# A change to a kernel

A Trainium2 kernel in raw Bass. Each change is traced through the code before it is run; then its result is given, and at the end why.

## The inputs

From the reference program:

~~~python
D_MODEL = 1024
BATCH = 1
SEQ = 1024
DEPTH = 1
EPS = 1e-6
POOL_WINDOWS = (2, 4, 8, 16)
POOL_GROUP = D_MODEL // 8
POOL_WIDTH = len(POOL_WINDOWS) * POOL_GROUP
DIL_PAIRS = ((128, 1), (512, 4), (2048, 16))
DIL_HEADS_PER_GROUP = 4
DIL_HEADS = len(DIL_PAIRS) * DIL_HEADS_PER_GROUP
DIL_HEAD_DIM = 64
DIL_QKV_WIDTH = DIL_HEADS * DIL_HEAD_DIM
DIL_OUT_WIDTH = DIL_HEADS_PER_GROUP * DIL_HEAD_DIM
REL_BUCKETS = 32
REL_MAX_DIST = 2048
SB_HEADS = 4
SB_HEAD_DIM = 128
SB_WIDTH = SB_HEADS * SB_HEAD_DIM
SB_BLOCK = 128
S5_WIDTH = D_MODEL // 2
S5_CH = 16
S5_GROUPS = S5_WIDTH // S5_CH
S5_STATE = 64
FFN_HIDDEN = ((8 * D_MODEL + 3 * 256 - 1) // (3 * 256)) * 256
N_BRANCHES = 4
IN_WIDTH = POOL_WIDTH + 3 * DIL_QKV_WIDTH + 3 * SB_WIDTH + S5_WIDTH
BRANCH_WIDTHS = (POOL_WIDTH, DIL_OUT_WIDTH, SB_WIDTH, S5_WIDTH)
BRANCH_WIDTH = sum(BRANCH_WIDTHS)
DN_HEAD_DIM = 128
DN_WIDTH = D_MODEL // 2
DN_HEADS = DN_WIDTH // DN_HEAD_DIM
SHORT_CONV = 4
GLA_VAL_DIM = 128
def setup_inputs(seed=0):
    out = dict(first_inputs(seed))
    for name, value in second_inputs(seed + 1).items():
        if name != "x":
            out[name + "_2"] = value
    return out
def setup_inputs(seed=0):
    import zlib
    import numpy as np
    out = dict(_drawn_inputs(seed))
    spreads = {}
    factors = {'pool_scale': 3.018,
     's5_a_re': 200.0,
     's5_a_im': 62.72,
     's5_log_dt': 64.0,
     's5_b_re': 64.0,
     's5_b_im': 64.0,
     's5_c_re': 64.0,
     's5_c_im': 64.0,
     'ffn_norm_g': 2.955}
    for name, (base, spread) in spreads.items():
        noise = np.random.default_rng([zlib.crc32(name.encode()), seed]).standard_normal(out[name].shape)
        drawn = base * np.exp(spread * noise) if base else spread * noise
        out[name] = jnp.asarray(drawn.astype(out[name].dtype))
    for name, factor in factors.items():
        out[name] = (out[name] * factor).astype(out[name].dtype)
    return out
~~~

## The kernel

This version passes the check below. Parts that the changes do not touch are left out, as marked.

~~~python
import math
import numpy as np
import concourse.bass as bass
from concourse import mybir
from concourse.alu_op_type import AluOpType as ALU
F32 = mybir.dt.float32
F32R = mybir.dt.float32r
I32 = mybir.dt.int32
ACT = mybir.ActivationFunctionType
AXX = mybir.AxisListType.X
T = 1024
NEG = -1.0e30
# ... lines 13 to 70 left out
PROJ = [("small", 28)]
# ... lines 72 to 80 left out
        for ft in fts:
            plan.append((name, ft, k0, kt))
    def merge(b, kt, beside=()):
        for ft in range(9):
# ... lines 85 to 95 left out
    tiles("w_in", range(34, 38), 8)
# ... lines 97 to 99 left out
    tiles("w_in", range(0, 4), 8)
    merge(0, 4)
    tiles("w_in", [4, 5], 8)
    for g in range(3):
        tiles("w_in", [10 + 2 * g, 11 + 2 * g, 16 + 2 * g, 17 + 2 * g] + ([6 + 2 * g, 7 + 2 * g] if g < 2 else []), 8)
# ... lines 105 to 107 left out
        tiles("w_in", [22 + h, 26 + h, 30 + h], 8)
# ... lines 109 to 137 left out
def used_part(i):
    if i + 2 < len(PLAN) and PLAN[i + 2][0].endswith("_s34"):
        return slice(4, 8)
    return slice(0, PLAN[i][3])
TB = 4 * T
SHARED = {
# ... lines 144 to 146 left out
    "pe_turned": "s5_ut s5_wt s5_yt yd_t dil_vT sb_vT abt_t tok kt_t gl_kT",
# ... lines 148 to 164 left out
    "seven_act": "sv_p1 sv_p5 t_hi",
    "seven_dve": "sv_u2 sv_u3 sv_c11 sv_c21 sv_c12 t_lo",
    "dil_pe": "dil_s dil_t dil_o",
# ... lines 168 to 175 stand in the diff
    "prep_act": "pp_ex pp_e1 pp_e2 pp_tm pp_ec",
    "prep_dve": "pp_ye pp_lb pp_d pp_m pp_at pp_l pp_z pp_qx",
    "chunk_pe": "rc_k rc_v rc_s rc_o",
# ... lines 179 to 185 left out
class Signals:
# ... lines 187 to 199 left out
    def give(self, kind, *which):
        return self.count(kind, which, 1)
    def land(self, kind, *which):
        return self.count(kind, which, 16)
    def at(self, kind, which):
        return SEMAPHORE.get(kind, kind), self.value[kind, which] if self.written else 0
class Counted:
    def then_inc(self, *a):
        return self
# ... lines 209 to 214 left out
    def dma_start(self, *a, **k):
        return self
    def matmul(self, *a, **k):
        return self
# ... lines 219 to 226 left out
    def scalar_tensor_tensor(self, *a, **k):
        return self
    def tensor_copy(self, *a, **k):
        return self
# ... lines 231 to 240 left out
class Engine:
    def __init__(self, e, signals, own):
        self.e, self.signals, self.own, self.n, self.past, self.products = e, signals, own, 0, {}, 0
    def wait_ge(self, kind, *which):
        if (kind, which) == (self.own, (0,)):
            return
        name, value = self.signals.at(kind, which)
        if value > self.past.get(name, 0):
            self.e.wait_ge(self.signals.sems[name], value)
            self.past[name] = value
# ... lines 251 to 256 left out
    def next_product(self, name, ft, k0=0):
# ... lines 258 to 272 left out
    def of(self, name):
        return self.aps[self.place[name]]
def build(nc, A, out, scr, spill, bsc, hid):
    from contextlib import ExitStack
    ctx = ExitStack()
    with ctx:
        sig = Signals(lambda kind: ctx.enter_context(nc.semaphore(kind)))
        give, land = sig.give, sig.land
# ... lines 281 to 285 left out
        def tile(name, addr, dt=F32):
            return mem(name, addr, [128, T], dt)
# ... lines 288 to 290 left out
        psum = Pairs(pairs)
        bank = Pairs(banks)
# ... lines 293 to 297 left out
        comb = mem("comb", base + 2496, [128, 64])
# ... lines 299 to 309 left out
        heap = base0 + 16 * TB
        y_at = heap + 8 * TB
        work_at = heap + 16 * TB
        Y = [mem("yhi", y_at, [128, 4, T], F32R), mem("ylo", y_at + 4 * TB, [128, 4, T], F32R)]
        merged = mem("merged", heap, [128, 8, T])
# ... lines 315 to 328 left out
        def weights_hi(act, i):
            ks = used_part(i)
# ... lines 331 to 333 left out
            act.e.copy(whis[place(i)][:, ks, :], raws[i % RING][:, ks, :]).then_inc(*give("w_hi", i))
        def weights_lo(dve, i):
            ks = used_part(i)
            dve.wait_ge("w_hi", i)
            dve.e.tensor_tensor(wlos[place(i)][:, ks, :], raws[i % RING][:, ks, :],
                                whis[place(i)][:, ks, :].bitcast(F32), ALU.subtract).then_inc(*give("w_lo", i))
        def begin_sp(sp, name, ft, k0=0):
# ... lines 341 to 344 left out
        def begin_act(act, name, ft, k0=0):
# ... lines 346 to 349 left out
        def begin_dve(dve, name, ft, k0=0):
            i = dve.next_product(name, ft, k0)
            if 1 <= i and i + 2 < len(PLAN):
                weights_lo(dve, i + 2)
            return i
        dense = [0, 1, 2]
# ... lines 356 to 359 left out
        def half_steps(pe, i, ps, xs, hf, order=None, done=True, signal=None):
            s, kt = place(i), PLAN[i][3]
            pe.wait_ge("w_lo", i)
            for at, k in enumerate(order or range(kt)):
                hi, lo, ready = xs[k]
# ... lines 365 to 370 left out
        def product_steps(pe, ring, name, ft, xs, *until, k0=0, order=None):
            i = pe.next_product(name, ft, k0)
            s, kt = i % RING, PLAN[i][3]
            assert kt == len(xs)
            ps = psum.take(pe, ring, i, *until)
            pe.wait_ge("w_lo", i)
            ins = None
            for at, k in enumerate(order or range(kt)):
                hi, lo, ready = xs[k]
                pe.wait_ge(*ready)
                for n, (w, x) in enumerate(((whis, hi), (whis, lo), (wlos, hi))):
                    for h in range(2):
                        ins = pe.e.matmul(ps[:, h * 512:(h + 1) * 512], w[s][:, k, :], x[:, h * 512:(h + 1) * 512],
                                          start=(at == 0 and n == 0), stop=(at == kt - 1 and n == 2))
                if at == kt - 1:
                    ins.then_inc(*give("prod", i))
                yield
        def product(*args, **kw):
            for _ in product_steps(*args, **kw):
                pass
# ... lines 391 to 406 left out
        def hi_of(act, dst, src, *signal):
            act.e.copy(dst, src).then_inc(*give(*signal))
        def lo_of(dve, dst, src, hi, *signal):
            dve.e.tensor_tensor(dst, src, hi.bitcast(F32), ALU.subtract).then_inc(*give(*signal))
# ... lines 411 to 423 left out
        def input_sp(sp):
            sp.e.dma_start(V, A["vecs"]).then_inc(*land("c_vecs"))
            for k in range(8):
                sp.e.dma_start(X[:, k, half[0]], A["xT"][:, k, half[0]]).then_inc(*land(f"lane{k}", "x"))
            load_weights(sp, 0)
            load_weights(sp, 1)
            for k in range(8):
                sp.e.dma_start(X[:, k, half[1]], A["xT"][:, k, half[1]]).then_inc(*land(f"away{k}", "x", 1))
# ... lines 432 to 443 left out
        def input_pe(pe):
# ... lines 445 to 450 left out
            first = [opened(pe, ring, "w_in", 34 + n, ("s5_u", n)) for n in range(2)]
# ... lines 452 to 466 left out
        def input_act(act):
            act.e.preload_act_table_set("natural_log_exp_and_others")
            def square(k, hf):
                act.wait_ge(f"away{k}", "x", 1) if hf else act.wait_ge(f"lane{k}", "x")
# ... lines 471 to 530 left out
        XNH = [(XH[0][:, k, :], XH[1][:, k, :], (("xn_lo", k, 0), ("xn_lo", k, 1))) for k in range(8)]
        XN = [(hi, lo, ready[1]) for hi, lo, ready in XNH]
# ... lines 533 to 546 left out
        dt_, mag, th, t1, t2, t3, co, si, cr, ci, tau, t4, nr, ni = W16
# ... lines 548 to 564 left out
        def s5_powers(dve):
# ... lines 566 to 620 left out
            dve.e.reciprocal(t1, t1).then_inc(*dve.step())
# ... lines 622 to 685 left out
        def slot_events(slot, begin_late, end_late):
            at = 0
            for name, n in SLOTS:
                first, last = at, at + n
                at = last
# ... lines 691 to 693 left out
            first = first if slot != "cl" else -1
# ... lines 695 to 725 left out
        def beside_sp(sp, slot):
            for kind, p in slot_events(slot, 0, 0):
# ... lines 728 to 730 left out
                elif name == "w_gate" and p < len(BESIDE) - 1:
                    sp.wait_ge("gate", ft // 8, ft % 8)
                    sp.e.dma_start(spill[:, 18 + ft, :], g_early).then_inc(*land("gate_out", ft // 8, ft % 8))
# ... lines 734 to 901 left out
        def s5_dve(dve):
# ... lines 903 to 905 left out
            for hf in range(2):
# ... lines 907 to 919 left out
                dve.e.scalar_tensor_tensor(flat4(y), flat4(y), -1.0, flat4(cltmp), ALU.mult, ALU.subtract).then_inc(*give("s5_cl", hf))
            dve.wait_ge("s5_cl", 1)
            dve.wait_ge("bsc")
            for hf in range(2):
# ... lines 924 to 936 left out
                dve.e.tensor_tensor(wr, wr, wt, ALU.subtract).then_inc(*give("s5_w", hf, 0))
# ... lines 938 to 964 left out
                ts(Q, P, MAGIC, MAGIC, ALU.add, ALU.subtract)
                dve.wait_ge(*dve.last)
                dve.e.tensor_tensor(Q, P, Q, ALU.subtract).then_inc(*give("s5_turn", hf, 0))
                dve.wait_ge("s5_turn", hf, 0)
                ts(P, P, 0.25, None, ALU.add)
                ts(R, P, MAGIC, MAGIC, ALU.add, ALU.subtract)
                dve.wait_ge(*dve.last)
                dve.e.tensor_tensor(R, P, R, ALU.subtract).then_inc(*give("s5_turn", hf, 1))
# ... lines 973 to 984 left out
                tt(Q, Q, R, ALU.subtract)
# ... lines 986 to 997 left out
                dve.e.tensor_tensor(H[0][:, :, 1:128], v8(P)[:, :, 0:127], v8(R)[:, :, 0:127], ALU.subtract).then_inc(*give("s5_h", hf, 0))
# ... lines 999 to 1006 left out
            for f in range(4):
                dve.wait_ge("gx_hi", f)
                lo_of(dve, Y[1][:, f, :], U[:, f, :], Y[0][:, f, :], "gx_lo", f)
# ... lines 1010 to 1018 left out
                dve.e.tensor_tensor(U[:, f, :], U[:, f, :], sgl[f % 2], ALU.mult).then_inc(*give("glu", f))
            for f in range(4):
                dve.wait_ge("ys5_hi", f)
                lo_of(dve, Y[1][:, f, :], U[:, f, :], Y[0][:, f, :], "ys5_lo", f)
        def cond_tiles(at):
            return [tile("adr", at + n * TB) for n in range(3)], [tile("ada", at + (3 + n) * TB) for n in range(2)]
        COND = {0: cond_tiles(work_at), 2: cond_tiles(work_at), 4: cond_tiles(work_at + 2 * TB + 8448)}
        def cond_sp(sp, j0):
            adr, _ = COND[j0]
            def load(i):
                j, k = j0 + i // 8, i % 8
                if i >= 3:
                    sp.wait_ge("ada", j0, i - 3)
                sp.e.dma_start(adr[i % 3], A["w_ada"][k, :, j * T:(j + 1) * T]).then_inc(*land(f"adr{i % 3}", j0, i))
# ... lines 1033 to 1041 left out
        def cond_dve(dve, j0):
            adr, ada = COND[j0]
# ... lines 1044 to 1064 left out
        def cond_pe(pe, j0):
            _, ada = COND[j0]
# ... lines 1067 to 1084 left out
        def merge_pe(pe, b, ys, branch=None, beside=iter(())):
            def gate(ft):
                if (b, ft) not in EARLY:
                    product(pe, dense, "w_gate", b * 8 + ft, XN, ("gate", b, ft))
            if b != 3:
                gate(0)
            for ft in range(8):
# ... lines 1092 to 1096 left out
                product(pe, dense, f"w_br{b}", ft, ys, ("merged", 3, ft) if b == 3 else ("br", b, ft))
# ... lines 1098 to 1101 left out
        def merge_act(act, b, clear, branch=None, done=None):
            def gate(ft):
# ... lines 1104 to 1110 left out
                if ft - 2 >= (1 if b == 3 else 0):
                    act.wait_ge("merged", b, ft - 2)
# ... lines 1113 to 1125 left out
        def merge_dve(dve, b, branch=None, beside=iter(()), done=None):
# ... lines 1127 to 1131 left out
            for ft in range(8):
# ... lines 1133 to 1141 left out
                if b == 3:
                    dve.e.tensor_tensor(merged[:, ft, :], psum.of(i), g, ALU.mult).then_inc(*give("merged", b, ft))
                else:
# ... lines 1145 to 1150 stand in the diff
                if done:
                    done(dve, ft)
            for _ in beside:
                pass
        def merge_sp(sp, b, clear, branch=None, beside=iter(())):
            def gate(ft):
                if (b, ft) not in EARLY:
                    begin_sp(sp, "w_gate", b * 8 + ft)
                elif (b, ft) not in RESIDENT:
                    if ft - 2 >= (1 if b == 3 else 0):
                        sp.wait_ge("merged", b, ft - 2)
# ... lines 1162 to 1164 left out
                    sp.e.dma_start(gate_buffer(b, ft), spill[:, 18 + 8 * b + ft, :]).then_inc(*land(f"gate_in{ft % 2}", b, ft))
# ... lines 1166 to 1178 left out
        def early_pe(pe, ring, gates):
            for b, ft in gates:
                yield from product_steps(pe, ring, "w_gate", 8 * b + ft, XN, ("gate_raw" if (b, ft) in RAW else "gate", b, ft))
# ... lines 1182 to 1198 left out
        def early_sp(sp, gates, into):
            for b, ft in gates:
# ... lines 1201 to 1203 left out
                if (b, ft) not in RESIDENT:
                    sp.wait_ge("gate_raw" if (b, ft) in RAW else "gate", b, ft)
                    sp.e.dma_start(spill[:, 18 + 8 * b + ft, :], into).then_inc(*land("gate_out", b, ft))
        PADW = 16
        cnt = mem("cnt", work_at, [128, 64])
        pw = mem("pw", work_at + 256, [128, 4, 128])
        psets = [[mem("pool", work_at + 2304 + (3 * a + b) * 4160, [128, PADW + T]) for b in range(3)] for a in range(2)]
        pool_top = work_at + 2304 + 6 * 4160
# ... lines 1212 to 1219 left out
        def pool_sp(sp):
            sp.wait_ge("merged", 3, 7)
# ... lines 1222 to 1240 left out
        def pool_act(act):
            act.wait_ge("merged", 3, 7)
# ... lines 1243 to 1257 left out
        def pool_dve(dve):
            dve.wait_ge("merged", 3, 7)
# ... lines 1260 to 1263 left out
            for g in range(4):
# ... lines 1265 to 1283 left out
                dve.e.tensor_tensor(dst[:, PADW:], dst[:, PADW:], u[:, PADW:], ALU.subtract).then_inc(*give("pool_m", g, 2))
# ... lines 1285 to 1317 left out
        def dil_sp(sp):
            sp.wait_ge("merged", 0, 7)
            sp.wait_ge("mod", 3)
            sp.e.dma_start(blkm, A["c_blk"]).then_inc(*land("c_blk"))
            def queries(g):
# ... lines 1323 to 1350 left out
        def dil_pe(pe):
            side_ring, s_ring, t_ring, o_ring, k_rings = [2], [3], [1], [0], ([1], [0])
            def queries(ring, g):
                for n, ft in enumerate((4 + 2 * g, 5 + 2 * g)):
                    yield from product_steps(pe, ring, "w_in", ft, XN, ("dil_q", g, n))
# ... lines 1356 to 1420 left out
        def dil_act(act):
            def queries(g):
# ... lines 1423 to 1450 left out
            act.wait_ge("merged", 0, 7)
# ... lines 1452 to 1475 left out
        def dil_dve(dve):
            def queries(g):
# ... lines 1478 to 1481 left out
            def scores(g, blk):
                u = 8 * g + blk
                W, k0 = dil_width(g, blk)
                cs = slice(256 - W, 256)
# ... lines 1486 to 1493 left out
                dve.e.scalar_tensor_tensor(S[:, :, cs], s4[:, :, cs], 0.125, bv[:, :, cs], ALU.mult, ALU.add).then_inc(*give("dil_sb", u))
                dve.wait_ge("dil_sb", u)
                if g == 2:
                    dve.wait_ge("c_blk")
                    dve.e.tensor_tensor(S[:, :, cs], S[:, :, cs], blkm.unsqueeze(1).to_broadcast([128, 4, 128]), ALU.add).then_inc(*dve.step())
# ... lines 1499 to 1501 left out
                dve.e.tensor_reduce(O[:, 256:260], S[:, :, cs], AXX, ALU.max).then_inc(*give("dil_m", u, 0))
# ... lines 1503 to 1516 left out
            for g in range(3):
                if g == 0:
                    drive([queries(0)])
# ... lines 1520 to 1524 left out
                side = queries(g + 1) if g < 2 else early_dve(dve, EARLY_DIL)
# ... lines 1526 to 1536 left out
                    pass
        dR = mem("dR", work_at + 2 * TB, [128, 3, 8, 264])
        dM = mem("dM", work_at + 2 * TB + 25344, [128, 8, 4])
        dE = mem("dE", work_at + 2 * TB + 25472, [128, 3, 8, 4])
# ... lines 1541 to 1548 stand in the diff
            sp.wait_ge("dil_o", 23)
            for g in range(3):
                sp.e.dma_start(dR[:, g, :, :], scr[g].rearrange("(a p) c -> p a c", p=128)).then_inc(*land(f"dR{g}"))
            for ft in (22, 26, 30):
                begin_sp(sp, "w_in", ft)
            sp.wait_ge("comb", 1)
            for _ in range(4):
# ... lines 1556 to 1562 stand in the diff
            for f, ring in enumerate((dense[0:1], [3])):
                ps = psum.take(pe, ring, f"yd{f}", ("yd_lo", f))
                pe.wait_ge("comb", 1)
                for a in range(8):
                    ins = pe.e.transpose(ps[:, a * 128:(a + 1) * 128], dR[:, 0, a, 128 * f:128 * f + 128], ident)
                ins.then_inc(*give("yd_t", f))
# ... lines 1569 to 1572 left out
        def combine_act(act):
# ... lines 1574 to 1578 left out
            act.e.mul(sb_first[0], psum.of(i), 128.0 ** -0.5).then_inc(*give("sb_q0", 0))
            i = begin_act(act, "w_in", 26)
            act.wait_ge("prod", i)
            act.e.copy(sb_first[1], psum.of(i)).then_inc(*give("sb_q0", 1))
            i = begin_act(act, "w_in", 30)
            for f in range(2):
                act.wait_ge("yd_t", f)
                hi_of(act, Y[0][:, f, :], psum.of(f"yd{f}"), "yd_hi", f)
# ... lines 1587 to 1593 stand in the diff
            for g in range(3):
                dve.wait_ge(f"dR{g}")
            tt(dM, m[0], m[1], ALU.max)
            tt(dM, dM, m[2], ALU.max)
            dve.wait_ge(*dve.last)
            for g in range(3):
                dve.e.tensor_tensor(dE[:, g, :, :], m[g], dM, ALU.subtract).then_inc(*give("comb_e", g))
# ... lines 1601 to 1603 left out
                tt(dD2, dE[:, g, :, :], dn[g], ALU.mult)
                tt(dD, dD, dD2, ALU.add)
            dve.wait_ge(*dve.last)
# ... lines 1607 to 1613 stand in the diff
                    v = dR[:, g, :, 64 * h:64 * h + 64]
                    dve.e.tensor_tensor(v, v, dE[:, g, :, HN_[h]:HN_[h] + 1].to_broadcast([128, 8, 64]), ALU.mult).then_inc(*dve.step())
            y = dR[:, 0, :, 0:256]
            dve.wait_ge(*dve.last)
            dve.e.tensor_tensor(y, y, dR[:, 1, :, 0:256], ALU.add).then_inc(*give("comb", 0))
# ... lines 1619 to 1624 stand in the diff
                lo_of(dve, Y[1][:, f, :], psum.of(f"yd{f}"), Y[0][:, f, :], "yd_lo", f)
            for _ in range(3):
                next(beside)
        sbv = tile("sbv", work_at)
        negU = mem("negU", work_at + TB, [128, 128])
# ... lines 1630 to 1638 stand in the diff
        YSB = [(Y[0][:, h, :], Y[1][:, h, :], ("ysb_lo", h, 1)) for h in range(4)]
        def sb_units():
            all_units = []
            for h in range(4):
                for qc in range(2):
                    nk = 4 * qc + 4
                    for kb in range(nk - 1, -1, -1):
                        off = max(0, kb - 4 * qc) * 128
                        all_units.append(dict(n=len(all_units), h=h, qc=qc, kb=kb, cs=slice(off, 512), qs=slice(qc * 512 + off, qc * 512 + 512),
                                              ds=slice(off, off + 128) if kb >= 4 * qc else None, first=(kb == nk - 1)))
            return [all_units[12 * h:12 * h + 12] for h in range(4)]
        SBU = sb_units()
        def sb_sp(sp):
# ... lines 1652 to 1676 stand in the diff
                pe.e.matmul(z[:, cs], rU, hi[:, cs], start=False, stop=True, skip_group_check=True)
                ins = pe.e.matmul(z[:, cs], rU, lo[:, cs], start=False, stop=True, skip_group_check=True)
                ins.then_inc(*give("sb_e", n, 0))
                if u["kb"] > 0:
                    c = bank.take(pe, col, f"sbc{n}", ("sb_acc", n, 1))
                    pe.e.matmul(c[:, cs], rO, hi[:, cs], start=True, stop=False)
                    pe.e.matmul(c[:, cs], rO, lo[:, cs], start=False, stop=True).then_inc(*give("sb_e", n, 1))
            def values(u):
                kb, cs, n = u["kb"], u["cs"], u["n"]
                o = f"sbo{u['h']}{u['qc']}"
# ... lines 1687 to 1697 stand in the diff
            def turned(h, x):
                ps = bank.take(pe, zring, f"sbvt{h}{x}", ("sb_vt", h, x))
                pe.wait_ge("sb_v", h) if h else pe.wait_ge("sb_q0", 2)
                transposed(pe, ps, (sbv if h else sb_first[2])[:, half[x]], 4, "sb_vT", h, x)
# ... lines 1702 to 1724 left out
                    pass
            for p in range(1, 4):
                psum.read_by[p] = [x for n in (2 * p, 2 * p + 1) for x in bank.read_by[n]]
# ... lines 1728 to 1737 stand in the diff
                act.wait_ge(*act.last)
# ... lines 1739 to 1750 stand in the diff
                    act.e.activation(t1[:, cs], z[:, cs], ACT.Exp).then_inc(*give("sb_w", n))
                else:
                    act.wait_ge("sb_z", n)
                    act.e.activation(t1[:, cs], t1[:, cs], ACT.Exp).then_inc(*give("sb_w", n))
            def values(u):
                if u["kb"] == 0:
                    h, qc = u["h"], u["qc"]
                    act.wait_ge("sb_o", u["n"])
                    act.e.copy(Y[0][:, h, qc * 512:qc * 512 + 512], bank.of(f"sbo{h}{qc}")).then_inc(*give("ysb_hi", h, qc))
            def qkv(h):
                for name, ft, fn in (("sb_q", 22, None), ("sb_k", 26, None), ("sb_v", 30, None)):
                    i = begin_act(act, "w_in", ft + h)
                    for _ in range(7):
                        yield
                    if name == "sb_q":
                        act.wait_ge("prod", i)
# ... lines 1767 to 1772 stand in the diff
                        act.e.copy(sbv, psum.of(i)).then_inc(*give("sb_v", h))
                    yield
            act.wait_ge("merged", 1, 7)
            act.wait_ge("mod", 5)
            act.wait_ge("c_negU")
            act.e.copy(rU, negU).then_inc(*give("sb_ones", 0))
            act.wait_ge("sb_mo")
            act.e.copy(rO, negO).then_inc(*give("sb_ones", 1))
# ... lines 1781 to 1799 left out
        def sb_pool(pool):
            def mask(t, ds, *signal):
                pool.e.affine_select(out=t[:, ds], in_=t[:, ds], pattern=[[1, 128]], compare_op=ALU.is_gt,
                                     fill=0.0, base=0, channel_multiplier=-1).then_inc(*give(*signal))
            for h in range(4):
                units = SBU[h]
                n = len(units)
                for i in range(n + 3):
# ... lines 1808 to 1832 stand in the diff
                    dve.e.memset(sbacc, 0.0).then_inc(*dve.step())
                else:
                    dve.wait_ge("sb_e", n, 1 if u["kb"] > 0 else 0)
                    dve.wait_ge(*dve.last)
                    dve.wait_ge("sb_acc", n - 1, 1)
                    dve.e.tensor_tensor(t1[:, cs], z[:, cs], sbacc[:, cs], ALU.add).then_inc(*give("sb_z", n))
                if u["kb"] > 0:
                    dve.wait_ge("sb_e", n, 1)
                    dve.wait_ge(*dve.last)
                    if not u["first"]:
                        dve.wait_ge("sb_z", n)
                    dve.e.tensor_tensor(sbacc[:, cs], sbacc[:, cs], bank.of(f"sbc{n}")[:, cs], ALU.add).then_inc(*give("sb_acc", n, 1))
            def values(u):
                if u["kb"] == 0:
                    h, qc = u["h"], u["qc"]
                    qs = slice(qc * 512, qc * 512 + 512)
                    dve.wait_ge("ysb_hi", h, qc)
                    lo_of(dve, Y[1][:, h, qs], bank.of(f"sbo{h}{qc}"), Y[0][:, h, qs], "ysb_lo", h, qc)
            def qkv(h):
                for name, ft in (("sb_q", 22), ("sb_k", 26), ("sb_v", 30)):
# ... lines 1853 to 1863 stand in the diff
            def turned(h):
                for x in range(2):
                    dve.wait_ge("sb_vT", h, x)
                    if h:
                        dve.wait_ge("sb_o", 12 * h - 1)
                    dve.e.tensor_copy(sbVt[:, 4 * x:4 * x + 4, :].rearrange("p a b -> p (a b)"), bank.of(f"sbvt{h}{x}")).then_inc(*give("sb_vt", h, x))
# ... lines 1870 to 1892 left out
        SG[2] = [sbv, tile("sg", work_at + TB)]
        WX = [mem("wxhi", work_at + 2 * TB, [128, 4, T], F32R), mem("wxlo", work_at + 6 * TB, [128, 4, T], F32R)]
        OUT0 = PLAN.index(("w_out", 0, 0, 8))
        MX = [((WX, Y)[k // 4][0][:, k % 4, :], (WX, Y)[k // 4][1][:, k % 4, :], ("mx_lo", k)) for k in range(8)]
        def merged_hi(act, ft):
            if ft < 4:
                act.wait_ge("merged", 2, ft)
                hi_of(act, MX[ft][0], merged[:, ft, :], "mx_hi", ft)
        def merged_lo(dve, ft):
            if ft < 4:
                dve.wait_ge("mx_hi", ft)
                lo_of(dve, MX[ft][1], merged[:, ft, :], MX[ft][0], "mx_lo", ft)
        X2 = merged
        xls = [tile("xl", base0 + (8 * n + 7) * TB) for n in range(2)]
        sq_acc = tile("sqacc", work_at)
        sq_tmp = tile("sqtmp", work_at + TB)
        HN = [(XH[0][:, k, :], XH[1][:, k, :], ("hn_lo", k)) for k in range(8)]
        def out_sp(sp):
            for ft in range(8):
# ... lines 1912 to 1915 left out
                sp.e.dma_start(xls[ft % 2], A["xT"][:, ft, :]).then_inc(*land(f"lane{ft % 2}", "x", ft))
# ... lines 1917 to 1920 left out
        def out_pe(pe):
            for ft in range(8):
                product(pe, dense, "w_out", ft, MX, ("x2", ft))
        def out_act(act):
            for k in range(4, 8):
                act.wait_ge("merged", 2, k)
                act.wait_ge("prod", OUT0 - 1)
                hi_of(act, MX[k][0], merged[:, k, :], "mx_hi", k)
# ... lines 1929 to 1937 left out
        def scaled_act(act, ft):
            act.wait_ge("hn_lo", ft)
            act.wait_ge(f"away{ft}", "x1")
            act.e.activation(X2[:, ft, :], X2[:, ft, :], ACT.Identity, scale=vec("ffn_g", ft)).then_inc(*give("hn_m", ft))
        def out_dve(dve):
# ... lines 1943 to 1949 left out
            for ft in range(8):
                i = begin_dve(dve, "w_out", ft)
                dve.wait_ge("prod", i)
                dve.wait_ge(f"lane{ft % 2}", "x", ft)
# ... lines 1954 to 1958 left out
                dve.e.scalar_tensor_tensor(HN[ft][1], X2[:, ft, :], vec("ffn_g", ft), HN[ft][0].bitcast(F32), ALU.mult, ALU.subtract).then_inc(*give("hn_lo", ft))
# ... lines 1960 to 1964 left out
        DOWN = (None, "w_down", "w_down2")
# ... lines 1966 to 1992 left out
        def store_x(sp, f, k):
            sp.e.dma_start(hid[:, 44 + k, :], X2[:, k, :]).then_inc(*land(f"away{k}", f"x{f}"))
        def store_x_half(sp, k, hf):
            sp.e.dma_start(hid[:, 44 + k, half[hf]], X2[:, k, half[hf]]).then_inc(*land(f"away{k}", "x2", hf))
        def load_x(sp, f, k):
            if k >= 4:
                for i in (20, 21):
                    sp.wait_ge(f"away{8 + i % 2}", f, i, 1)
# ... lines 2001 to 2004 left out
            sp.e.dma_start(X2[:, k, :], hid[:, 44 + k, :]).then_inc(*land(f"away{k}", "in", f))
        def store_hidden(sp, f, i):
            sp.wait_ge(f"f{f}_lo", i)
            for m in range(2):
                sp.e.dma_start(hid[:, 2 * i + m, :], HS[i % 2][m].bitcast(F32)).then_inc(*land(f"away{8 + i % 2}", f, i, m))
# ... lines 2010 to 2012 left out
        def load_hidden(sp, f, i):
# ... lines 2014 to 2025 left out
            sp.wait_ge(f"away{8 + i % 2}", f, i, 1)
            for m in range(2):
                sp.e.dma_start(HIDDEN[i][m].bitcast(F32), hid[:, 2 * i + m, :]).then_inc(*land(f"lane{n}", f, i, m))
# ... lines 2029 to 2073 left out
        def input_sums(eng, f):
# ... lines 2075 to 2082 left out
            eng.e.tensor_tensor(m["11"], m["12"], m["11"], ALU.subtract).then_inc(*give(done, 1))
            blocks(4)
            eng.e.tensor_tensor(m["12"], m["22"], m["12"], ALU.subtract).then_inc(*give(done, 3))
            eng.wait_ge(done, 1)
            eng.e.tensor_tensor(m["22"], m["22"], m["11"], ALU.subtract).then_inc(*give(done, 2))
            eng.wait_ge(done, 2)
            eng.e.tensor_tensor(m["21"], m["21"], m["22"], ALU.subtract).then_inc(*give(done, 4))
        def ffn_pool(pool, f):
# ... lines 2091 to 2093 left out
            for i in range(plain, 23):
                n = PAIR[f][min(i, 21)]
                a, b, s = (raws[(n + x) % RING] for x in range(3))
                if i < 22:
# ... lines 2098 to 2102 left out
                    pool.e.tensor_tensor(s[:, 4:8, :], s[:, 0:4, :], a[:, 0:4, :], ALU.subtract).then_inc(*give("w_sum", n + 2))
                if i > plain:
                    results_pool(pool, f, i - 1, FUV[(i - 1) % 2][:, half[1]] if f == 1 else GSG[1][:, FPAD + 512:])
                if i < 22:
                    pool.wait_ge("w_lo", n)
                    pool.e.tensor_tensor(a[:, 0:4, :], a[:, 0:4, :], b[:, 0:4, :], ALU.subtract).then_inc(*pool.step())
                    pool.wait_ge("w_sum", n + 2)
                    pool.e.tensor_tensor(a[:, 4:8, :], a[:, 4:8, :], s[:, 4:8, :], ALU.subtract).then_inc(*give("w_sum", n + 3))
# ... lines 2111 to 2118 left out
        def sum_lo(dve, f, j):
            dve.wait_ge("t_hi", f, j)
            dve.e.tensor_tensor(TF[j][1], SUMS[f][SUM_AT[j]], TF[j][0].bitcast(F32), ALU.subtract).then_inc(*give("t_lo", f, j))
# ... lines 2122 to 2141 left out
        def p1_act(act, f, i):
# ... lines 2143 to 2146 left out
            else:
                for k in range(4):
                    act.wait_ge(f"away{k}", "x2", 1)
# ... lines 2150 to 2184 left out
        def hidden_hi(act, f, i, src):
            act.wait_ge(f"f{f}_h", i)
            if i >= 2:
                act.wait_ge(f"away{8 + i % 2}", f, i - 2, 1)
            else:
                act.wait_ge("t_lo", f, 2)
                act.wait_ge("t_lo", f, 4)
                if f == 2:
                    for k in range(4, 8):
                        act.wait_ge(f"away{k}", "x2", 1)
            hi_of(act, HS[i % 2][0], src, f"f{f}_hi", i)
        def hidden_lo(dve, f, i, src):
            dve.wait_ge(f"f{f}_hi", i)
            if i >= 2:
                dve.wait_ge(f"away{8 + i % 2}", f, i - 2, 1)
            lo_of(dve, HS[i % 2][1], src, HS[i % 2][0], f"f{f}_lo", i)
        def down_pe(pe, f, c):
# ... lines 2202 to 2204 left out
            if c == 0:
                first = [product_steps(pe, dense, DOWN[f], ft, hs, (f"f{f}_x", 0, ft), k0=k0) for ft in range(3)]
# ... lines 2207 to 2288 left out
        def ffn1_dve(dve, before_root):
# ... lines 2290 to 2329 left out
            for c, k0, n in PARTS[:LAST]:
                for ft in range(8):
# ... lines 2332 to 2336 left out
                    dve.wait_ge("f1_x", c - 1, ft) if c else dve.wait_ge(f"away{ft}", "in", 1)
# ... lines 2338 to 2367 left out
        def ffn2_pe(pe):
            first = [opened(pe, dense, "w_up2", ft, ("f2_raw", v, i)) for ft, v, i in ((0, 0, 0), (22, 1, 0), (1, 0, 1))]
# ... lines 2370 to 2395 left out
        def down_half(pe, f, ft, hf, hs, inside=None):
# ... lines 2397 to 2414 left out
        def ffn2_act(act):
# ... lines 2416 to 2459 left out
            for c, k0, n in PARTS:
                for ft in range(16 if c == LAST else 8):
                    if ft < 8:
                        begin_act(act, "w_down2", ft, k0)
                    if c == 0:
# ... lines 2465 to 2471 left out
                        act.wait_ge(f"away{ft}", "in", 2)
# ... lines 2473 to 2608 left out
        def ln_centre_dve(dve, ln, k, hf, mu, X, *ready):
            dve.wait_ge(*ready, k, hf)
            x = X[:, k, half[hf]]
            dve.e.tensor_tensor(x, x, mu[:, half[hf]], ALU.subtract).then_inc(*give(f"{ln}_c", k, hf))
# ... lines 2613 to 2620 left out
        def ln_last_act(act, ln, k, hf, X):
# ... lines 2622 to 2627 left out
            if hf == 0:
                act.wait_ge(f"away{k}", "x2", 0)
# ... lines 2630 to 2711 left out
        def ln0_centre_dve(dve, k, hf):
            dve.wait_ge("f1_x", LAST, k, hf)
            x = X2[:, k, half[hf]]
            dve.e.scalar_tensor_tensor(x, x, vec("fin_g", k), L0[hf][4], ALU.mult, ALU.subtract).then_inc(*give("ln0_c", k, hf))
# ... lines 2716 to 2808 left out
        wk_at = ft_at + 10 * TB + 1536
# ... lines 2810 to 2814 left out
        for kind, ft in PROJ:
# ... lines 2816 to 2856 left out
        def away_landed(eng, hp):
            if hp:
                for n in range(2):
                    eng.wait_ge(f"away{4 + n}", "lo")
# ... lines 2861 to 3097 left out
        def proj_pe(pe):
# ... lines 3099 to 3126 left out
            first = []
# ... lines 3128 to 3161 left out
        def proj_act(act):
# ... lines 3163 to 3215 left out
            first = [begin_act(act, "w_in2", PROJ[0][1])]
# ... lines 3217 to 4009 left out
        psum.read_by, psum.place = {}, {}
        bank.read_by, bank.place = {}, {}
# ... lines 4012 to 4065 left out
def kernel(**inputs):
# ... lines 4067 to 4073 left out
    spill = nc.dram_tensor("spill", (128, 50, T), F32, kind="Internal").ap()
# ... lines 4075 to 4080 left out
~~~

## The check

Each version is built for the chip and then run in the instruction-level simulator with its race detector on. The run must end, and the outputs must be finite and agree with the reference within bounds. A version can fail by a data race, a semaphore race, a deadlock, NaN or inf, wrong values, a read of memory that it has not written, or a refusal by the build. The simulator fills memory that was never written with NaN and refuses most reads of bytes that still belong to an earlier tile.

## Change 1, to the kernel above

~~~diff
--- before.py
+++ after.py
@@ -168,8 +168,8 @@
     "dil_act": "dil_q dil_k dil_v dil_e dil_p",
     "dil_dve": "dil_sb dil_m dil_oc dil_vt",
     "sb_pe": "sb_s sb_e sb_o",
-    "sb_act": "sb_q0 sb_q sb_v sb_l sb_hi sb_w sb_ones",
-    "sb_dve": "sb_sp sb_acc sb_z sb_vt sb_k sb_mo",
+    "sb_act": "sb_q0 sb_q sb_k sb_v sb_l sb_hi sb_w sb_ones",
+    "sb_dve": "sb_sp sb_acc sb_z sb_vt sb_ql sb_kl sb_mo",
     "proj_act": "sm raw2 conv_silu z_out v_raw gqk put",
     "proj_dve": "conv unit vt",
     "prep_pe": "pp_bg pp_a pp_q pp_t pp_y pp_zT pp_tx",
@@ -1145,6 +1145,8 @@
                     dve.e.tensor_tensor(g, psum.of(i), g, ALU.mult).then_inc(*give("br", b, ft))
                     dve.wait_ge("br", b, ft)
                     dve.wait_ge("merged", BEFORE[b], ft)
+                    if b == 2 and ft >= 4:
+                        dve.wait_ge(f"lane{ft}", "mg")
                     dve.e.tensor_tensor(merged[:, ft, :], merged[:, ft, :], g, ALU.add).then_inc(*give("merged", b, ft))
                 next(beside, None)
                 next(beside, None)
@@ -1541,8 +1543,10 @@
         dD = mem("dD", work_at + 2 * TB + 25856, [128, 8, 4])
         dD2 = mem("dD2", work_at + 2 * TB + 25984, [128, 8, 4])
         SG[1] = [tile("sg", work_at + n * TB) for n in range(2)]
-        sb_first = [tile("sbfirst", y_at + n * TB) for n in (3, 7, 2)]
+        sb_first = [tile("sbfirst", y_at + 3 * TB, F32R), tile("sbfirst", y_at + 7 * TB, F32R), tile("sbfirst", y_at + 2 * TB)]
         YDIL = [(Y[0][:, f, :], Y[1][:, f, :], ("yd_lo", f)) for f in range(2)]
+        def low_query(dve, h, i):
+            dve.e.scalar_tensor_tensor(sb_lows[h][0], psum.of(i), 128.0 ** -0.5, sb_qk[h % 2][0].bitcast(F32), ALU.mult, ALU.subtract).then_inc(*give("sb_ql", h))
         def combine_sp(sp, beside):
             for u in range(20, 24):
                 dil_stored(sp, u)
@@ -1556,7 +1560,7 @@
                 next(beside)
         def combine_pe(pe, beside):
             for n, ft in enumerate((22, 26)):
-                product(pe, dense, "w_in", ft, XN, ("sb_q0", n))
+                product(pe, dense, "w_in", ft, XN, (("sb_ql", "sb_kl")[n], 0))
             steps = product_steps(pe, dense, "w_in", 30, XN, ("sb_q0", 2))
             for _ in range(3):
                 next(steps)
@@ -1587,7 +1591,7 @@
             act.wait_ge("prod", i)
             act.e.copy(sb_first[2], psum.of(i)).then_inc(*give("sb_q0", 2))
         def combine_dve(dve, beside):
-            begin_dve(dve, "w_in", 22)
+            queries = begin_dve(dve, "w_in", 22)
             ts, tt, stt, cp = s5_small(dve)
             m = [dR[:, g, :, 256:260] for g in range(3)]
             dn = [dR[:, g, :, 260:264] for g in range(3)]
@@ -1607,7 +1611,9 @@
             dve.e.reciprocal(dD, dD).then_inc(*dve.step())
             for g in range(3):
                 if g == 1:
-                    begin_dve(dve, "w_in", 26)
+                    keys = begin_dve(dve, "w_in", 26)
+                    dve.wait_ge("sb_q0", 0)
+                    low_query(dve, 0, queries)
                 tt(dE[:, g, :, :], dE[:, g, :, :], dD, ALU.mult)
                 dve.wait_ge(*dve.last)
                 for h in range(4):
@@ -1619,6 +1625,8 @@
             dve.wait_ge("comb", 0)
             dve.e.tensor_tensor(y, y, dR[:, 2, :, 0:256], ALU.add).then_inc(*give("comb", 1))
             begin_dve(dve, "w_in", 30)
+            dve.wait_ge("sb_q0", 1)
+            lo_of(dve, sb_lows[0][1], psum.of(keys), sb_first[1], "sb_kl", 0)
             next(beside)
             for f in range(2):
                 dve.wait_ge("yd_hi", f)
@@ -1630,9 +1638,11 @@
         negO = mem("negO", work_at + TB + 512, [128, 128])
         rU = mem("rU", work_at + TB + 1024, [128, 128], F32R)
         rO = mem("rO", work_at + TB + 1536, [128, 128], F32R)
-        sb_qk = [sb_first[0:2], [tile("sbqk", work_at + 6144 + n * TB) for n in range(2)]]
+        sb_qk = [sb_first[0:2], [tile("sbqk", work_at + 6144 + n * TB, F32R) for n in range(2)]]
+        sb_lows = [[tile("sblow", at, F32R) for at in pair] for pair in
+                   ((y_at + 6 * TB, work_at + 34816), (heap + 4 * TB, heap + 5 * TB), (heap + 6 * TB, heap + 7 * TB), (heap + 4 * TB, heap + 5 * TB))]
         sbVt = mem("sbVt", work_at + 14336, [128, 8, 128])
-        wk_at = [(work_at + 18432 + 4096 * n, work_at + 18432 + 4096 * n + 2048) for n in range(5)]
+        wk_at = [(work_at + 18432 + 4096 * n, work_at + 18432 + 4096 * n + 2048) for n in range(4)]
         sbwk = [(mem("sbt1", x, [128, 512]), mem("sbt2", y, [128, 512]), mem("sbhi", x, [128, 512], F32R), mem("sblo", y, [128, 512], F32R))
                 for x, y in wk_at]
         sbacc = mem("sbacc", work_at + 38912, [128, 512])
@@ -1652,25 +1662,32 @@
             sp.wait_ge("merged", 1, 7)
             sp.wait_ge("mod", 5)
             sp.e.dma_start(negU, A["c_negU"]).then_inc(*land("c_negU"))
+            for ft in range(4, 8):
+                sp.e.dma_start(spill[:, ft - 4, :], merged[:, ft, :]).then_inc(*land(f"away{ft}", "mg"))
             for h in range(1, 4):
                 for ft in (22 + h, 26 + h, 30 + h):
                     begin_sp(sp, "w_in", ft)
             drive([early_sp(sp, EARLY_SB, sbv)])
+            sp.wait_ge("sb_s", 47)
+            for ft in range(4, 8):
+                sp.wait_ge(f"away{ft}", "mg")
+                sp.e.dma_start(merged[:, ft, :], spill[:, ft - 4, :]).then_inc(*land(f"lane{ft}", "mg"))
         def sb_pe(pe):
             ring, zring, col, oring = [0], [2, 3, 4], [5], [6, 7]
             def scores(u):
                 kb, cs = u["kb"], u["cs"]
                 qT, kT = sb_qk[u["h"] % 2]
                 z = bank.take(pe, zring, f"sbz{u['n']}", ("sb_w" if u["first"] else "sb_z", u["n"]))
-                if u["h"]:
-                    pe.wait_ge("sb_q", u["h"])
-                    pe.wait_ge("sb_k", u["h"])
-                else:
-                    pe.wait_ge("sb_q0", 1)
-                pe.e.matmul(z[:, cs], kT[:, kb * 128:kb * 128 + 128], qT[:, u["qs"]], start=True, stop=True).then_inc(*give("sb_s", u["n"]))
+                qlo, klo = sb_lows[u["h"]]
+                ks = slice(kb * 128, kb * 128 + 128)
+                pe.wait_ge("sb_ql", u["h"])
+                pe.wait_ge("sb_kl", u["h"])
+                pe.e.matmul(z[:, cs], kT[:, ks], qT[:, u["qs"]], start=True, stop=False)
+                pe.e.matmul(z[:, cs], kT[:, ks], qlo[:, u["qs"]], start=False, stop=False)
+                pe.e.matmul(z[:, cs], klo[:, ks], qT[:, u["qs"]], start=False, stop=True).then_inc(*give("sb_s", u["n"]))
             def weights(u):
                 cs, n = u["cs"], u["n"]
-                _, _, hi, lo = sbwk[n % 5]
+                _, _, hi, lo = sbwk[n % 4]
                 z = bank.of(f"sbz{n}")
                 pe.wait_ge("sb_lo", n)
                 pe.wait_ge("sb_ones", 1)
@@ -1687,11 +1704,11 @@
                 ob = bank.take(pe, oring, o, ("ysb_hi", u["h"], u["qc"]), ("ysb_lo", u["h"], u["qc"])) if u["first"] else bank.of(o)
                 pe.wait_ge("sb_y" if u["ds"] else "sb_w", n)
                 pe.wait_ge("sb_vt", u["h"], 1)
-                pe.e.matmul(ob[:, cs], sbVt[:, kb, :], sbwk[n % 5][0][:, cs], start=u["first"], stop=(kb == 0),
+                pe.e.matmul(ob[:, cs], sbVt[:, kb, :], sbwk[n % 4][0][:, cs], start=u["first"], stop=(kb == 0),
                             skip_group_check=True).then_inc(*give("sb_o", n))
             def qkv(h):
-                yield from product_steps(pe, ring, "w_in", 22 + h, XN, ("sb_q", h))
-                yield from product_steps(pe, ring, "w_in", 26 + h, XN, ("sb_k", h))
+                yield from product_steps(pe, ring, "w_in", 22 + h, XN, ("sb_ql", h))
+                yield from product_steps(pe, ring, "w_in", 26 + h, XN, ("sb_kl", h))
                 yield from product_steps(pe, ring, "w_in", 30 + h, XN, ("sb_v", h))
             for p in range(2, 8):
                 bank.read_by[p] = [x for x in psum.read_by.get(p // 2, ())]
@@ -1728,10 +1745,10 @@
         def sb_act(act):
             def scores(u):
                 cs, n = u["cs"], u["n"]
-                z, t1 = bank.of(f"sbz{n}"), sbwk[n % 5][0]
+                z, t1 = bank.of(f"sbz{n}"), sbwk[n % 4][0]
                 act.wait_ge("sb_s", n)
-                if n >= 5:
-                    act.wait_ge("sb_o", n - 5)
+                if n >= 4:
+                    act.wait_ge("sb_o", n - 4)
                 act.e.activation(t1[:, cs], z[:, cs], ACT.Abs).then_inc(*act.step())
                 act.wait_ge(*act.last)
                 act.e.activation(t1[:, cs], t1[:, cs], ACT.Exp, scale=-1.0).then_inc(*act.step())
@@ -1739,12 +1756,12 @@
                 act.e.activation(t1[:, cs], t1[:, cs], ACT.Ln, bias=1.0).then_inc(*give("sb_l", n))
             def parts(u):
                 cs, n = u["cs"], u["n"]
-                _, t2, hi, _ = sbwk[n % 5]
+                _, t2, hi, _ = sbwk[n % 4]
                 act.wait_ge("sb_masked" if u["ds"] else "sb_sp", n)
                 act.e.copy(hi[:, cs], t2[:, cs]).then_inc(*give("sb_hi", n))
             def weights(u):
                 cs, n = u["cs"], u["n"]
-                t1, z = sbwk[n % 5][0], bank.of(f"sbz{n}")
+                t1, z = sbwk[n % 4][0], bank.of(f"sbz{n}")
                 last_e = ("sb_e", n, 1 if u["kb"] > 0 else 0)
                 if u["first"]:
                     act.wait_ge(*last_e)
@@ -1767,6 +1784,9 @@
                         if h >= 2:
                             act.wait_ge("sb_o", 12 * (h - 1) - 1)
                         act.e.mul(sb_qk[h % 2][0], psum.of(i), 128.0 ** -0.5).then_inc(*give("sb_q", h))
+                    if name == "sb_k":
+                        act.wait_ge("prod", i)
+                        hi_of(act, sb_qk[h % 2][1], psum.of(i), "sb_k", h)
                     if name == "sb_v":
                         act.wait_ge("prod", i)
                         act.wait_ge("sb_vT", h - 1, 1)
@@ -1808,25 +1828,25 @@
                     if i < n and units[i]["ds"]:
                         u = units[i]
                         pool.wait_ge("sb_sp", u["n"])
-                        mask(sbwk[u["n"] % 5][1], u["ds"], "sb_masked", u["n"])
+                        mask(sbwk[u["n"] % 4][1], u["ds"], "sb_masked", u["n"])
                     if 0 <= i - 2 < n and units[i - 2]["ds"]:
                         u = units[i - 2]
                         pool.wait_ge("sb_w", u["n"])
-                        mask(sbwk[u["n"] % 5][0], u["ds"], "sb_y", u["n"])
+                        mask(sbwk[u["n"] % 4][0], u["ds"], "sb_y", u["n"])
         def sb_dve(dve):
             def scores(u):
                 cs, n = u["cs"], u["n"]
-                t1, t2 = sbwk[n % 5][0:2]
+                t1, t2 = sbwk[n % 4][0:2]
                 dve.wait_ge("sb_l", n)
                 dve.e.scalar_tensor_tensor(t2[:, cs], bank.of(f"sbz{n}")[:, cs], 0.0, t1[:, cs], ALU.max, ALU.add).then_inc(*give("sb_sp", n))
             def parts(u):
                 cs, n = u["cs"], u["n"]
-                _, t2, hi, lo = sbwk[n % 5]
+                _, t2, hi, lo = sbwk[n % 4]
                 dve.wait_ge("sb_hi", n)
                 dve.e.tensor_tensor(lo[:, cs], t2[:, cs], hi[:, cs].bitcast(F32), ALU.subtract).then_inc(*give("sb_lo", n))
             def weights(u):
                 cs, n = u["cs"], u["n"]
-                t1, z = sbwk[n % 5][0], bank.of(f"sbz{n}")
+                t1, z = sbwk[n % 4][0], bank.of(f"sbz{n}")
                 if u["first"]:
                     if n:
                         dve.wait_ge("sb_z", n - 1)
@@ -1853,11 +1873,16 @@
                     i = begin_dve(dve, "w_in", ft + h)
                     for _ in range(7):
                         yield
-                    if name == "sb_k":
-                        dve.wait_ge("prod", i)
+                    if name == "sb_q":
+                        for ft in range(4, 8):
+                            dve.wait_ge(f"away{ft}", "mg")
+                        dve.wait_ge("sb_q", h)
                         if h >= 2:
                             dve.wait_ge("sb_o", 12 * (h - 1) - 1)
-                        dve.e.tensor_copy(sb_qk[h % 2][1], psum.of(i)).then_inc(*give("sb_k", h))
+                        low_query(dve, h, i)
+                    if name == "sb_k":
+                        dve.wait_ge("sb_k", h)
+                        lo_of(dve, sb_lows[h][1], psum.of(i), sb_qk[h % 2][1], "sb_kl", h)
                     yield
             dve.wait_ge("merged", 1, 7)
             dve.e.memset(negO, -1.0).then_inc(*give("sb_mo"))
~~~

### Trace

1. Hunks in order.
- SHARED: `sb_k` moves to the ACT group; `sb_ql` and `sb_kl` join the DVE group.
- merge_dve: b = 2, ft >= 4 waits `lane{ft}`, "mg".
- sb_first: queries and keys become F32R; `low_query` is added.
- combine_pe: banks of products 22 and 26 are released by `sb_ql` and `sb_kl`.
- combine_dve: two new DVE writes, `sb_lows[0][0]` and `sb_lows[0][1]`.
- Tiles: `sb_qk[1]` F32R; `sb_lows` at y_at+6TB, work_at+34816 and heap+4..7 TB; wk_at goes from 5 sets to 4.
- sb_sp: merged 4..7 stored to spill 0..3 and reloaded after `sb_s` 47.
- sb_pe: three F32R matmuls per score block. Ring index 5 becomes 4 in all engines.
- sb_act: key high part. sb_dve: low query and low key.

2. SHARED. `sb_k` is now given by `hi_of` on ACT, both for h >= 1 and nowhere on DVE. `sb_ql` comes from `low_query`, `sb_kl` from `lo_of`, both on DVE. Each group has one incrementing engine. Closed.

3. Score arithmetic. z = k_hi q_hi + k_hi q_lo + k_lo q_hi. `low_query` forms psum*128^-0.5 - q_hi with one PSUM tensor input and one SBUF input; legal for VectorE. start is True only on the first of three and stop only on the last; outputs cover `z[:, cs]` each time. The block's bank is its own sbz slot. Closed.

4. Release of PSUM in combine. Bank of product 22: ACT reads it (`sb_q0` 0), DVE waits `sb_q0` 0, then reads and gives `sb_ql` 0. PE's later take waits `sb_ql` 0, so it follows both readers. Product 26 works likewise through `sb_q0` 1 and `sb_kl` 0. Could PE deadlock? The yd0 transposes take dense[0:1], which may wait `sb_ql` 0; DVE gives that at g == 1, before `comb` 1 and after ACT's copy of product 22. ACT needs prod 22 and, ahead of it, VectorE's `comb_e`. Product 26 needs its w_lo, issued by earlier begins. No cycle in the printed lines.

5. Four work sets. `act.wait_ge("sb_o", n - 4)` guards set n % 4. In units of progress, the scores of unit n run in the pipeline with values of an earlier unit; Pool's loop shows stages i (scores) and i-2 (weights), with `range(n + 3)`, so values are at i-3. At scores of unit n, values of n-3 lie in the same trip and n-4 in the trip before. The wait on n-4 needs no later instruction. All `% 5` in the printed lines became `% 4`. Closed.

6. merged 4..7. The store waits `merged` 1,7. `low_query` for h = 1 waits all four `away{ft}`, "mg" before writing heap+4TB. Head 1 uses 4,5; head 2 uses 6,7; head 3 uses 4,5 again after `sb_o` 23, head 1's last unit (12..23). Reload waits `sb_s` 47, the last score matmul, and ft 4..7 reads spill after its away signal. merge_dve waits the lane before its add. Spill slots 0..3 against their earlier users: those lines are left out.

7. Byte map from work_at with TB = 4096. sbv 0..4096, negU..rO 4096..6144, sb_qk[1] 6144..14336, sbVt 14336..18432, sets 18432..34816, `sb_lows[0][1]` 34816..38912, sbacc 38912..40960. Within the sb phase nothing overlaps. But `sb_lows[0][1]` is written earlier, in combine_dve, so combine's and merge 1's tenants count too.

8. Combine's own tiles: dR 8192..33536, dM to 33664, dE 33664..34048, dD ..34176, dD2 ..34304. All end below 34816. SG[1] is 0..8192. Clear.

9. What about the conditioning? `COND = {... 4: cond_tiles(work_at + 2 * TB + 8448)}`: base 16640. adr tiles: 16640, 20736, 24832, ending 28928. ada tiles: `at + (3 + n) * TB` = 28928 and 33024. ada[1] therefore spans 33024..37120. `sb_lows[0][1]` begins at 34816, so 37120 - 34816 = 2304 bytes are common: columns 0..575 of head 0's low keys.

10. When does COND[4] run? Its base is exactly dR[:, 1] (8192 + 8448), one group past the `y` kept in dR[:, 0] for the transposes. Its ada[1] also covers dM, dE and dD. So it can start only once `comb` 1 has consumed dR[:, 1:3]. combine_sp agrees: `sp.wait_ge("comb", 1)` then `for _ in range(4): ... next(beside)`. It must end before attention, since the sb code waits `mod` 5 before its setup. The call passing `beside` is left out, but address and waits leave the span from `comb` 1 to the start of sb.

11. In combine_dve the new `lo_of(dve, sb_lows[0][1], ..., "sb_kl", 0)` stands just before the first `next(beside)` after `comb` 1. The ada products come after it. `cond_dve` takes `adr, ada`, and SP's adr reuse waits `ada` i-3, so DVE fills ada after reading adr. Sixteen trips over two ada tiles fill ada[1] repeatedly. Columns 0..575 of klo are overwritten with conditioning products.

12. Is klo rewritten before use? `lo_of` for head 0 occurs only in combine; the sb loop's qkv starts at h = 1. PE's head 0 scores wait `sb_ql` 0 and `sb_kl` 0, both already given, and read `klo[:, ks]` for kb 0..7. Blocks 0..3 and half of block 4 (columns 512..575) hold conditioning data. The third matmul adds it times q_hi. A proper low part is only a rounding remainder of the key, whereas this is finite product data. Head 0 logits for more than half the keys are wrong.

13. Is this a race rather than wrong values? PE's read is after the ada writes through `mod` and `ada` traffic. The DVE pair, klo write then ada[1] write, is on one engine; whether cond_dve waits on a previous own step in between is in lines left out. That leaves a data race possible and the wrong values certain. The bytes are written, so no NaN fill is met.

14. `sb_lows[0][0]` at y_at+6TB is Y[1] slot 2, whereas YDIL uses slots 0 and 1. Head 2's `ysb_lo` writes slot 2 long after head 0's scores. Closed.

15. Ranking: the overlap of ada[1] (33024..37120) with head 0's low keys (34816..38912) is met on every schedule and gives finite wrong scores. A same-engine write-after-write report is the runner-up. The forecast is a mismatch with the reference.

Verdict before the run: it gives wrong values (chance of passing: 8 in 100).

### Result

The version read memory that it had not written, or went out of bounds.

~~~text
RuntimeError: Attempt to read data for sbuf tensor sblow_153_201 (id: 158) accessed memory that's potentially conflicting with
  - ada_104_152 (line 284, 
~~~

## Trying a fix

Steps 9 to 12 already found this fault. The message's `sblow_153_201` is head 0's low key tile and `ada_104_152` the conditioning tile at 33024..37120, which shares bytes 34816..37120 with it. The message is cut inside that entry, so further names may be missing.

~~~diff
--- before.py
+++ after.py
@@ -1023,5 +1023,6 @@
         def cond_tiles(at):
             return [tile("adr", at + n * TB) for n in range(3)], [tile("ada", at + (3 + n) * TB) for n in range(2)]
-        COND = {0: cond_tiles(work_at), 2: cond_tiles(work_at), 4: cond_tiles(work_at + 2 * TB + 8448)}
+        COND = {0: cond_tiles(work_at), 2: cond_tiles(work_at),
+                4: ([tile("adr", work_at + 2 * TB + 8448 + n * TB) for n in range(3)], [tile("ada", work_at + (2 + n) * TB) for n in range(2)])}
         def cond_sp(sp, j0):
             adr, _ = COND[j0]
@@ -1628,4 +1629,5 @@
             dve.wait_ge("sb_q0", 1)
             lo_of(dve, sb_lows[0][1], psum.of(keys), sb_first[1], "sb_kl", 0)
+            dve.wait_ge("yd_t", 1)
             next(beside)
             for f in range(2):
~~~

Both `ada` tiles move to 8192..16384, inside `dR[:, 0]`, and `adr` stays at 16640..28928, so nothing of the conditioning reaches 34816. VectorE waits `yd_t` 1 before the first `next(beside)`, so the transposes have read `dR[:, 0]`. They need only `comb` 1 and banks whose releases were given before it, so no cycle is visible. Risks are left-out users of 8192..16384 during merge 1, the spill slots, and a second fault behind the first. Chance of passing: 70 in 100.

The patched version passed the check.

The run confirms that taking the conditioning off head 0's low keys cures the fault; it tested both hunks together, and the patched version was not run on a chip. VectorE's first conditioning trip cannot start before both transposes are done. The forecast's "They need only `comb` 1 and banks" is false: they also follow three steps of product 30, behind its `w_lo`. That the banks were free in time rests on left-out lines.

## Why change 1 failed

The deciding rule is the check's own: most reads of bytes that another tile has since taken are refused, and this matmul's read is one of them. Before the change the fifth `wk_at` set held this span, but only attention filled it, after the wait for `mod` 5, so nothing there had to outlive the conditioning.

A chip would be harmed (not run): columns 0..575 of the low keys are lost, and head 0 multiplies finite conditioning data into its scores.

The trace in hindsight. Steps 9 to 12 found the right bytes; step 13 went wrong in classing them. It said "The bytes are written, so no NaN fill is met" and called a race possible and wrong values certain. It took unwritten memory for the one thing that stops a read, although the check's text also says the simulator "refuses most reads of bytes that still belong to an earlier tile".

Unit 0 has kb = 3 and reads low-key columns 384..511, all of them in the shared span, so the stop likely comes there, before any output can be compared. Step 15's ranking was therefore also wrong. The same-engine write-after-write that step 13 left open has no shared bytes in the patched version.

To carry over. When a tile's first write moves into an earlier phase, compare its byte range with every tile live until its last read, work run "beside" included. If another tile's write to shared bytes falls between, this simulator refuses most later reads of those bytes rather than letting wrong values reach the output.
